# A transformer layer with retention, sparse-index attention and a gated MLP

A Trainium2 kernel in Tile, and a series of changes to it. Each change is traced through the code, then its result is given.

The kernel splits activations and weights into float32r high and low parts and forms each projection from three matmuls per slice of the contraction, which accumulate in PSUM tiles of tags `d` and `u`. It loads `xT` and `w0`, builds rotary tables, derives index queries and keys in the generator `index_rope`, and interleaves that generator, feature projections, top-k selection, token projections and retention through Python generators. Attention, the output mix, two layer norms and a gated MLP follow, with weights streamed through three-slot tags `raw`, `wh` and `wl`. The scheduler orders the engines by tracking reads and writes of tiles. A tile gets its slot at its first write, in code order within its tag.

## The inputs

The reference program's inputs, by name, type and shape:

~~~text
x: float32 [1, 512, 1024]
positions: int32 [1, 512]
w_in: float32 [1, 1024, 4168]
ret_gn_gain: float32 [1, 512]
w_out: float32 [1, 1024, 1024]
ln_mix_gain: float32 [1, 1024]
ln_mix_bias: float32 [1, 1024]
w_gate_up: float32 [1, 1024, 5632]
w_down: float32 [1, 2816, 1024]
ln_ffn_gain: float32 [1, 1024]
ln_ffn_bias: float32 [1, 1024]
~~~

## The kernel

This version passes the check below.

~~~python
import math
from contextlib import ExitStack
import numpy as np
import concourse.bass as bass
import concourse.tile as tile
from concourse import mybir
from concourse._compat import with_exitstack
F32 = mybir.dt.float32
F32R = mybir.dt.float32r
I32 = mybir.dt.int32
AF = mybir.ActivationFunctionType
ALU = mybir.AluOpType
P = 128
S = 512
D = 1024
KT = D // P
NB = S // P
FH = 2816
NF = FH // P
HEADS = 4
IH = 8
TOPK = 128
EPS = 1e-5
ALPHA = 2.0 ** 0.25
ATT_SCALE = 128.0 ** -0.5
IDX_SCALE = (64.0 ** -0.5) * float(np.float32(8.0 ** -0.5))
MASKED = -3.0e38
TAKEN = -3.4e38
TAKEN_EDGE = -3.35e38
NEG = -1.0e30
MAGIC = 12582912.0
TWO_PI = 2.0 * math.pi
MANUAL = False
BIG = TWO_PI * 4096.0
def _parts(value, cuts):
    out, rest = [], value
    for c in cuts:
        q = math.floor(rest / 2.0 ** c) * 2.0 ** c
        out.append(q)
        rest -= q
    return out, rest
BIG_PARTS, BIG_REST = _parts(BIG, (8, 1, -6, -13, -20))
PI_PARTS, PI_REST = _parts(TWO_PI, (-9, -21))
BIG_TAIL = BIG - BIG_PARTS[0] - BIG_PARTS[1] - BIG_PARTS[2]
@with_exitstack
def hybrid_layer_kernel(ctx: ExitStack, tc: tile.TileContext, xT, x, pos, w0, wf, wt, wo,
                        wgu, wd, gng, lmg, lmb, lfg, lfb, ident_d, cols_d, masks_d, decay_d, out):
    nc = tc.nc
    V, A, G, T = nc.vector, nc.scalar, nc.gpsimd, nc.tensor
    const = ctx.enter_context(tc.tile_pool(name="const", bufs=1))
    big = ctx.enter_context(tc.tile_pool(name="big", bufs=1))
    wp = ctx.enter_context(tc.tile_pool(name="wp", bufs=3))
    tp = ctx.enter_context(tc.tile_pool(name="tp", bufs=14))
    sp = ctx.enter_context(tc.tile_pool(name="sp", bufs=6))
    if MANUAL:
        ctx.enter_context(tc.manual_schedule())
    psp = ctx.enter_context(tc.tile_pool(name="psp", bufs=4, space=bass.MemoryType.PSUM))
    def psd(name):
        return psp.tile([P, 512], F32, tag="d", name=name)
    def psu(name):
        return psp.tile([P, 512], F32, tag="u", name=name)
    def tmp(name, dt=F32):
        return tp.tile([P, 512], dt, tag="t", name=name)
    def unit(tag, name, dt=F32):
        return big.tile([P, 4, S], dt, tag=tag, name=name)
    def dma(dst, src):
        nc.sync.dma_start(dst, src)
    def row(v, n):
        return bass.AP(tensor=v.tensor, offset=v.offset, ap=[[0, P], [1, n]])
    def split(eng_lo, hi, lo, src):
        A.copy(hi, src)
        eng_lo.tensor_tensor(lo, src, hi.bitcast(F32), op=ALU.subtract)
    def mm3(acc, lh, ll, rh, rl, first, last):
        T.matmul(acc, lhsT=lh, rhs=rh, start=first, stop=False)
        T.matmul(acc, lhsT=lh, rhs=rl, start=False, stop=False)
        T.matmul(acc, lhsT=ll, rhs=rh, start=False, stop=last)
    xh2 = [unit(f"X{i}", f"xh{i}", F32R) for i in range(2)]
    xl2 = [unit(f"X{2 + i}", f"xl{i}", F32R) for i in range(2)]
    xh = [xh2[kt // 4][:, kt % 4] for kt in range(KT)]
    xl = [xl2[kt // 4][:, kt % 4] for kt in range(KT)]
    cols = const.tile([P, 4], F32, name="cols")
    pos_i = tp.tile([P, S], I32, tag="t", name="pos_i")
    w0r, xr = [], []
    for kt in range(KT):
        r = wp.tile([P, 640], F32, tag="raw", name=f"w0r{kt}")
        q = tmp(f"xr{kt}")
        nc.scalar.dma_start(q, xT[kt]) if kt == 0 else dma(q, xT[kt])
        dma(r, w0[kt])
        w0r.append(r)
        xr.append(q)
        if kt == 1:
            dma(cols, cols_d)
            dma(pos_i, row(pos, S))
    ident = const.tile([P, P], F32, name="ident")
    masks = const.tile([P, 2, P], F32, name="masks")
    dma(ident, ident_d)
    dma(masks, masks_d)
    tables = unit("s7", "tables")
    CT, ST, CI, SI = (tables[:, i] for i in range(4))
    def rotary_tables():
        ang = tmp("ang")
        rr = tmp("rr")
        hh = tmp("hh")
        kk = tmp("kk")
        V.tensor_copy(rr, pos_i)
        V.tensor_scalar(ang, rr, cols[:, 0:1], None, op0=ALU.mult)
        V.tensor_scalar(hh, ang, 1.0 / BIG, MAGIC, op0=ALU.mult, op1=ALU.add)
        V.tensor_scalar(hh, hh, MAGIC, None, op0=ALU.subtract)
        def sub_mul(dst, mult, const_, src):
            V.scalar_tensor_tensor(dst, in0=mult, scalar=-const_, in1=src, op0=ALU.mult, op1=ALU.add)
        for c in BIG_PARTS[:3]:
            sub_mul(ang, hh, c, ang)
        sub_mul(rr, hh, BIG_TAIL, ang)
        V.tensor_scalar(kk, rr, 1.0 / TWO_PI, MAGIC, op0=ALU.mult, op1=ALU.add)
        V.tensor_scalar(kk, kk, MAGIC, None, op0=ALU.subtract)
        sub_mul(ang, kk, PI_PARTS[0], ang)
        sub_mul(ang, hh, BIG_PARTS[3], ang)
        sub_mul(ang, hh, BIG_PARTS[4], ang)
        sub_mul(ang, kk, PI_PARTS[1], ang)
        sub_mul(ang, hh, BIG_REST, ang)
        sub_mul(ang, kk, PI_REST, ang)
        V.tensor_scalar(kk, ang, 1.0 / TWO_PI, MAGIC, op0=ALU.mult, op1=ALU.add)
        V.tensor_scalar(kk, kk, MAGIC, None, op0=ALU.subtract)
        sub_mul(ang, kk, TWO_PI, ang)
        A.activation(ST, ang, AF.Sin, scale=cols[:, 1:2])
        A.activation(rr, ang, AF.Abs)
        A.activation(CT, rr, AF.Sin, scale=-1.0, bias=cols[:, 2:3])
        for q in range(4):
            nc.scalar.dma_start(CI[32 * q:32 * q + 32], CT[0:64:2])
            nc.scalar.dma_start(SI[32 * q:32 * q + 32], ST[64 * (q // 2):64 * (q // 2) + 64:2])
    acc0 = [psd(f"acc0_{i}") for i in range(4)] + [psu("acc0_4")]
    for kt in range(KT):
        wh = wp.tile([P, 640], F32R, tag="wh", name=f"w0h{kt}")
        wl = wp.tile([P, 640], F32R, tag="wl", name=f"w0l{kt}")
        if kt == 0:
            V.tensor_copy(wh, w0r[kt])
            A.copy(xh[kt], xr[kt])
            V.tensor_tensor(wl, w0r[kt], wh.bitcast(F32), op=ALU.subtract)
            G.tensor_tensor(xl[kt], xr[kt], xh[kt].bitcast(F32), op=ALU.subtract)
        else:
            split(V if kt % 2 else G, xh[kt], xl[kt], xr[kt])
            split(V, wh, wl, w0r[kt])
        if kt == 1:
            rotary_tables()
        for p, (a, b) in enumerate(((wh, xh), (wl, xh), (wh, xl))):
            for i in range(5):
                o = 0 if i == 0 else P
                T.matmul(acc0[i][:, o:], lhsT=a[:, i * P:i * P + P], rhs=b[kt][:, o:],
                         start=(kt == 0 and p == 0), stop=(kt == KT - 1 and p == 2))
    def rope(dst, src, ct, st, lo=0):
        t1 = tmp("rt1")
        t2 = tmp("rt2")
        n = slice(lo, S)
        V.tensor_tensor(t1[:, n], src[:, n], ct[:, n], op=ALU.mult)
        V.tensor_tensor(t2[0:64, n], src[64:128, n], st[64:128, n], op=ALU.mult)
        V.tensor_tensor(t2[64:128, n], src[0:64, n], st[0:64, n], op=ALU.mult)
        if dst is not None:
            G.tensor_tensor(dst, t1[:, n], t2[:, n], op=ALU.add)
        return t1, t2
    M = S - P
    qa = big.tile([P, 4, M], F32R, tag="s4", name="qa")
    qb = big.tile([P, 4, M], F32R, tag="s5", name="qb")
    ql = big.tile([P, 4, M], F32R, tag="s6", name="ql")
    kk3 = big.tile([P, 3, S], F32R, tag="s8", name="kk3")
    kh, kl = kk3[:, 0], (kk3[:, 1], kk3[:, 2])
    iwr = tmp("iwr")
    iw = const.tile([P, NB, IH], F32, name="iw")
    def index_rope():
        G.memset(kk3[:, 1:].bitcast(F32), 0.0)
        A.activation(iwr, acc0[0], AF.Copy, scale=IDX_SCALE)
        t1, t2 = rope(None, acc0[0], CI, SI)
        ks = tmp("ks")
        G.tensor_tensor(ks, t1, t2, op=ALU.add)
        for b in (0, 64):
            for i in range(2):
                d = slice(b + 32 * i, b + 32 * i + 32)
                s = slice(b, b + 32)
                A.copy(kh[d], ks[s])
            V.tensor_tensor(kl[0][s], ks[s], kh[s].bitcast(F32), op=ALU.subtract)
            V.tensor_tensor(kl[1][d], ks[s], kh[s].bitcast(F32), op=ALU.subtract)
        yield
        for i in range(4):
            qs = tmp("qs")
            rope(qs[:, P:], acc0[1 + i], CI, SI, P)
            A.copy(qa[:, i], qs[:, P:])
            A.copy(qb[:, i], qs[:, P:])
            G.tensor_tensor(ql[:, i], qs[:, P:], qa[:, i].bitcast(F32), op=ALU.subtract)
            yield
        nc.gpsimd.dma_start(qa[32:64].bitcast(F32), ql[0:32].bitcast(F32))
        nc.gpsimd.dma_start(qa[96:128].bitcast(F32), ql[64:96].bitcast(F32))
        nc.gpsimd.dma_start(qb[0:32].bitcast(F32), ql[32:64].bitcast(F32))
        nc.gpsimd.dma_start(qb[64:96].bitcast(F32), ql[96:128].bitcast(F32))
        iwp = psu("iwp")
        for j in range(1, NB):
            T.transpose(iwp[:, j * P:(j + 1) * P], iwr[:, j * P:(j + 1) * P], ident)
        A.copy(iw[:, 1:], iwp.rearrange("p (j c) -> p j c", c=P)[:, 1:, 32:32 + IH])
        yield
    stream = []
    for c in range(8):
        stream.append((wf[c], "GG"))
        if c == 7:
            stream += [(wt[1, i], "GG") for i in range(2)]
    stream += [(wt[g, i], "GG") for g in (2, 0) for i in range(2)]
    for pair in range(2):
        stream += [(wo[c], "VG") for c in range(4)]
    stream += [(wgu[f], "VV") for f in range(NF)]
    stream += [(wd[c], "VV") for c in range(NF // 2)]
    ready, taken, raws = [], [0], {}
    def prepare():
        k = len(ready)
        if k >= 2 * len(stream):
            return
        src, engs = stream[k // 2]
        if k % 2 == 0:
            raws[0] = wp.tile([P, 2, 1024], F32, tag="raw", name=f"raw{k // 2}")
            dma(raws[0], src)
        h = wp.tile([P, 1024], F32R, tag="wh", name=f"wh{k}")
        l = wp.tile([P, 1024], F32R, tag="wl", name=f"wl{k}")
        split(V if engs[k % 2] == "V" else G, h, l, raws[0][:, k % 2])
        ready.append((h, l))
    def weight(ahead=2):
        k = taken[0]
        taken[0] += 1
        while len(ready) < min(k + 1 + ahead, 2 * len(stream)):
            prepare()
        return ready[k]
    akT = unit("s0", "akT")
    aqT = unit("s1", "aqT")
    rkT = unit("s2", "rkT")
    rqT = unit("s3", "rqT")
    feats = [akT, aqT, rkT, rqT]
    gnb = const.tile([P, S], F32, name="gnb")
    dma(gnb, row(gng, S))
    def proj_feature(c):
        for i in range(2):
            h, l = weight()
            acc = psd(f"pf{c}_{i}")
            for kt in range(KT):
                cs = slice(kt * P, kt * P + P)
                mm3(acc, h[:, cs], l[:, cs], xh[kt], xl[kt], kt == 0, kt == KT - 1)
            rope(feats[c // 2][:, 2 * (c % 2) + i], acc, CT, ST)
            yield
    tok = {}
    def proj_token(g):
        tok[g] = unit(("s4", "s5", "s6")[g], ("av", "rv", "grg")[g])
        accs = [psd(f"pt{g}_{b}") for b in range(NB)]
        for c in range(4):
            h, l = weight()
            for b in range(NB):
                bs = slice(b * P, b * P + P)
                for k in range(2):
                    kt = 2 * c + k
                    ks = slice(k * S, k * S + S)
                    mm3(accs[b], xh[kt][:, bs], xl[kt][:, bs], h[:, ks], l[:, ks], kt == 0, kt == KT - 1)
                if c == 3:
                    if g == 2:
                        sg = tmp("sg")
                        A.activation(sg, accs[b], AF.Silu)
                        G.tensor_tensor(tok[g][:, b], sg, gnb, op=ALU.mult)
                    else:
                        A.copy(tok[g][:, b], accs[b])
            yield
    score = unit("s9", "score")
    def logits(j):
        n = (j + 1) * P
        acc = score[:, j]
        qs = slice((j - 1) * P, j * P)
        for h in range(IH):
            lp = psu(f"lg{j}_{h}")
            q = (qa, qb)[h % 2][:, h // 2, qs]
            T.matmul(lp[:, :n], lhsT=q, rhs=kh[:, :n], start=True, stop=False)
            T.matmul(lp[:, :n], lhsT=q, rhs=kl[h % 2][:, :n], start=False, stop=True)
            rl = tmp("rl")
            A.activation(rl[:, :n], lp[:, :n], AF.Relu)
            wcol = iw[:, j, h:h + 1]
            if h == 0:
                V.tensor_scalar(acc[:, :n], rl[:, :n], wcol, 0.0, op0=ALU.mult, op1=ALU.add)
            else:
                V.scalar_tensor_tensor(acc[:, :n], in0=rl[:, :n], scalar=wcol, in1=acc[:, :n], op0=ALU.mult, op1=ALU.add)
        d = slice(j * P, n)
        V.tensor_tensor(acc[:, d], acc[:, d], masks[:, 0], op=ALU.add)
    def topk(j):
        n = (j + 1) * P
        a = score[:, j, :n]
        for it in range(TOPK // 8):
            m8 = sp.tile([P, 8], F32, tag="m8", name="m8")
            V.max(m8, a)
            V.match_replace(out=a, in_to_replace=m8, in_values=a, imm_value=TAKEN)
            yield
        V.tensor_scalar(a, a, TAKEN_EDGE, NEG, op0=ALU.is_gt, op1=ALU.mult)
        yield
    def chain(*its):
        for it in its:
            yield from it
    def interleave(main, *sides):
        credit = [0.0] * len(sides)
        for _ in main:
            for i, (it, ratio) in enumerate(sides):
                credit[i] += ratio
                while credit[i] >= 1.0 and next(it, "end") != "end":
                    credit[i] -= 1.0
    def drain(it):
        for _ in it:
            pass
    half = const.tile([P, 4], F32, name="half")
    G.memset(half, -0.5)
    def rstd_of(var, n):
        e = sp.tile([P, 4], F32, tag="ve", name="ve")
        r = sp.tile([P, 4], F32, tag="rs", name="rs")
        V.tensor_scalar(e[:, :n], var, EPS, None, op0=ALU.add)
        G.tensor_tensor(r[:, :n], e[:, :n], half[:, :n], op=ALU.pow)
        return r
    mixt = {}
    def put_mix(g, b, src):
        bs = slice(b * P, b * P + P)
        s3 = src.rearrange("p (k c) -> p k c", c=P)
        mh, ml = mixt[g]
        A.copy(mh[:, :, bs], s3)
        V.tensor_tensor(ml[:, :, bs], s3, mh[:, :, bs].bitcast(F32), op=ALU.subtract)
    rt = {}
    def ret_score(b, h):
        sc = psu(f"rs{b}_{h}")
        n = (b + 1) * P
        for d in range(b + 1):
            j = b - d
            T.matmul(sc[:, d * P:(d + 1) * P], lhsT=rkT[:, h, j * P:(j + 1) * P],
                     rhs=rqT[:, h, b * P:(b + 1) * P], start=True, stop=True)
        st = tmp("rst")
        V.tensor_tensor(st[:, :n], sc[:, :n], rt["decay"][:, h, :n], op=ALU.mult)
        rt[b, h] = st
    def ret_inner(b, h):
        if h == 0:
            rt[b] = psu(f"ri{b}")
        hs = slice(h * P, h * P + P)
        for d in range(b + 1):
            T.matmul(rt[b][:, hs], lhsT=rt[b, h][:, d * P:(d + 1) * P], rhs=tok[1][:, b - d, hs],
                     start=(d == 0), stop=(d == b))
    def ret_norm(b):
        st = sp.tile([P, 4, 6], F32, tag="st", name="st")
        mv = sp.tile([P, 4, 2], F32, tag="mv", name="mv")
        for h in range(HEADS):
            V.bn_stats(st[:, h], rt[b][:, h * P:(h + 1) * P])
        for h in range(HEADS):
            V.bn_aggr(mv[:, h], st[:, h])
        r = rstd_of(mv[:, :, 1], 4)
        z = tmp("rz")
        for h in range(HEADS):
            hs = slice(h * P, h * P + P)
            V.tensor_scalar(z[:, hs], rt[b][:, hs], mv[:, h, 0:1], r[:, h:h + 1], op0=ALU.subtract, op1=ALU.mult)
        rt[b] = z
    def ret_gate(b):
        zz = tmp("rzz")
        V.tensor_tensor(zz, rt[b], tok[2][:, b], op=ALU.mult)
        zp = psu(f"rz{b}")
        for h in range(HEADS):
            hs = slice(h * P, h * P + P)
            T.transpose(zp[:, hs], zz[:, hs], ident)
        put_mix(0, b, zp)
    def retention():
        units = [(b, h) for b in range(NB) for h in range(HEADS)]
        for i in range(len(units) + 1):
            if i < len(units):
                ret_score(*units[i])
            if i >= 1:
                ret_inner(*units[i - 1])
                if units[i - 1][1] == HEADS - 1:
                    ret_norm(units[i - 1][0])
            yield
    at = {}
    def att_score(b, h):
        n = (b + 1) * P
        sc = psu(f"as{b}_{h}")
        T.matmul(sc[:, :n], lhsT=aqT[:, h, b * P:n], rhs=akT[:, h, :n], start=True, stop=True)
        bias = masks[:, 1] if b == 0 else score[:, b, :n]
        st = tmp("ast")
        mx = sp.tile([P, 4], F32, tag="mx", name="mx")
        V.tensor_tensor_reduce(out=st[:, :n], in0=sc[:, :n], in1=bias, scale=1.0, scalar=-3.0e38,
                               op0=ALU.add, op1=ALU.max, accum_out=mx[:, 0:1])
        V.tensor_scalar(mx[:, 1:2], mx[:, 0:1], -ATT_SCALE, None, op0=ALU.mult)
        e = tmp("ae")
        A.activation(e[:, :n], st[:, :n], AF.Exp, scale=ATT_SCALE, bias=mx[:, 1:2], accum_out=mx[:, 2:3])
        V.reciprocal(mx[:, 3:4], mx[:, 2:3])
        p = tmp("ap")
        V.tensor_scalar(p[:, :n], e[:, :n], mx[:, 3:4], None, op0=ALU.mult)
        at[b, h] = p
    def att_tr(b, h):
        n = (b + 1) * P
        pt = psu(f"apt{b}_{h}")
        for j in range(b + 1):
            js = slice(j * P, j * P + P)
            T.transpose(pt[:, js], at[b, h][:, js], ident)
        pts = tmp("apts")
        A.copy(pts[:, :n], pt[:, :n])
        at[b, h] = pts
    def att_pv(b, h):
        if h == 0:
            at[b] = psu(f"ao{b}")
        hs = slice(h * P, h * P + P)
        for j in range(b + 1):
            T.matmul(at[b][:, hs], lhsT=tok[0][:, j, hs], rhs=at[b, h][:, j * P:(j + 1) * P],
                     start=(j == 0), stop=(j == b))
        if h == HEADS - 1:
            put_mix(1, b, at[b])
    def scores(b):
        for h in range(HEADS):
            att_score(b, h)
    def values(b):
        for i in range(HEADS + 1):
            if i < HEADS:
                att_tr(b, i)
            if i >= 1:
                att_pv(b, i - 1)
    ir = index_rope()
    next(ir)
    interleave(chain(*[proj_feature(c) for c in range(4)]), (ir, 1.0))
    drain(ir)
    for j in range(1, NB):
        logits(j)
    tk = chain(topk(1), topk(2), topk(3))
    interleave(chain(*[proj_feature(c) for c in range(4, 8)], proj_token(1)), (tk, 3.0))
    rt["decay"] = unit("s7", "decay")
    dma(rt["decay"], decay_d)
    mixt[0] = unit("s8", "mrh", F32R), unit("s10", "mrl", F32R)
    rets = retention()
    interleave(proj_token(2), (tk, 3.0), (rets, 2.0))
    interleave(proj_token(0), (tk, 3.0), (rets, 2.3))
    drain(tk)
    drain(rets)
    mixt[1] = unit("X0", "mah", F32R), unit("X1", "mal", F32R)
    x1p = [big.tile([P, 2, D], F32, tag=f"X{2 + i}", name=f"x1_{i}") for i in range(2)]
    x1 = [x1p[b // 2][:, b % 2] for b in range(NB)]
    gb = big.tile([P, 2, D], F32, tag="s2", name="gbm")
    for b in range(NB):
        dma(x1[b], x[b * P:(b + 1) * P])
    for i, v in enumerate((lmg, lmb)):
        dma(gb[:, i], row(v, D))
    def norm(y, halves, g, store=None):
        st = sp.tile([P, 2, 6], F32, tag="lst", name="lst")
        mv = sp.tile([P, 2], F32, tag="lmv", name="lmv")
        for i in range(2):
            cs = slice(i * S, i * S + S)
            V.scalar_tensor_tensor(y[:, cs], in0=y[:, cs], scalar=ALPHA, in1=halves[i], op0=ALU.mult, op1=ALU.add)
            V.bn_stats(st[:, i], y[:, cs])
        V.bn_aggr(mv, st)
        r = rstd_of(mv[:, 1:2], 1)
        for i in range(2):
            cs = slice(i * S, i * S + S)
            V.scalar_tensor_tensor(y[:, cs], in0=y[:, cs], scalar=mv[:, 0:1], in1=g[:, 0, cs], op0=ALU.subtract, op1=ALU.mult)
        for i in range(2):
            cs = slice(i * S, i * S + S)
            V.scalar_tensor_tensor(y[:, cs], in0=y[:, cs], scalar=r[:, 0:1], in1=g[:, 1, cs], op0=ALU.mult, op1=ALU.add)
            if store is not None:
                dma(store[:, cs], y[:, cs])
    yh = [unit(t, f"yh{i}", F32R) for i, t in enumerate(("s3", "s5"))]
    yl = [unit(t, f"yl{i}", F32R) for i, t in enumerate(("s6", "s7"))]
    def turn(b):
        bs = slice(b * P, b * P + P)
        for i in range(2):
            tr = psu(f"tr{b}_{i}")
            for k in range(4):
                T.transpose(tr[:, k * P:(k + 1) * P], x1[b][:, (4 * i + k) * P:(4 * i + k + 1) * P], ident)
            s3 = tr.rearrange("p (k c) -> p k c", c=P)
            A.copy(yh[i][:, :, bs], s3)
            V.tensor_tensor(yl[i][:, :, bs], s3, yh[i][:, :, bs].bitcast(F32), op=ALU.subtract)
    accm = {}
    def mix_part(pair, g):
        bl = (2 * pair, 2 * pair + 1)
        if g == 0:
            for b in bl:
                accm[b] = [psd(f"mx{b}_{i}") for i in range(2)]
        mh, ml = mixt[g]
        ws = []
        def go(k, b):
            bs = slice(b * P, b * P + P)
            while len(ws) <= k:
                ws.append(weight(0 if len(ws) == 3 else 1 if len(ws) == 2 else 2))
            h, l = ws[k]
            for i in range(2):
                cs = slice(i * S, i * S + S)
                mm3(accm[b][i], mh[:, k, bs], ml[:, k, bs], h[:, cs], l[:, cs], g == 0 and k == 0, g == 1 and k == 3)
        if g == 0:
            for k in range(4):
                for b in bl:
                    go(k, b)
                yield
        else:
            for k in range(2):
                for b in bl:
                    go(k, b)
            yield
            for b in bl:
                for k in range(2, 4):
                    go(k, b)
                norm(x1[b], accm[b], gb)
                yield
    scores(0)
    ret_gate(0)
    ret_gate(1)
    m = mix_part(0, 0)
    next(m)
    scores(1)
    next(m)
    values(0)
    ret_gate(2)
    next(m)
    scores(2)
    next(m)
    values(1)
    ret_gate(3)
    drain(m)
    m = mix_part(0, 1)
    next(m)
    values(2)
    next(m)
    scores(3)
    drain(m)
    m = mix_part(1, 0)
    next(m)
    turn(0)
    next(m)
    values(3)
    next(m)
    turn(1)
    drain(m)
    drain(mix_part(1, 1))
    gf = big.tile([P, 2, D], F32, tag="s9", name="gbf")
    for i, v in enumerate((lfg, lfb)):
        dma(gf[:, i], row(v, D))
    hu = [unit(t, f"hu{i}") for i, t in enumerate(("s0", "s1", "s4", "s8", "s10", "X0"))]
    def hT(f):
        return hu[f // 4][:, f % 4]
    def gate_up(f, parts):
        ws, accs = [], []
        for i in range(2):
            ws.append(weight(1))
            accs.append((psd if f % 2 else psu)(f"gu{f}_{i}"))
        for lo, hi in parts:
            ts = slice(lo, hi)
            for i in range(2):
                h, l = ws[i]
                for kt in range(KT):
                    cs = slice(kt * P, kt * P + P)
                    mm3(accs[i][:, ts], h[:, cs], l[:, cs], yh[kt // 4][:, kt % 4, ts], yl[kt // 4][:, kt % 4, ts],
                        kt == 0, kt == KT - 1)
            yield
        sg = tmp("fg")
        A.activation(sg, accs[0], AF.Silu)
        V.tensor_tensor(hT(f), sg, accs[1], op=ALU.mult)
    first = [gate_up(f, ((0, 256), (256, 512))) for f in range(1)]
    for g in first:
        next(g)
    turn(2)
    turn(3)
    for g in first:
        drain(g)
    for f in range(1, NF):
        drain(gate_up(f, ((0, S),)))
    accd = [[(psu, psd)[b % 2](f"dn{b}_{i}") for i in range(2)] for b in range(NB)]
    LATE = 3
    late = []
    for c in range(NF // 2):
        for i in range(2):
            f = 2 * c + i
            h, l = weight(2 if f < NF - LATE else 0)
            th = tmp("th", F32R)
            tl = tmp("tl", F32R)
            split(V, th, tl, hT(f))
            if f >= NF - LATE:
                late.append((f, h, l, th, tl))
                continue
            for b in range(NB):
                bs = slice(b * P, b * P + P)
                for n in range(2):
                    cs = slice(n * S, n * S + S)
                    mm3(accd[b][n], th[:, bs], tl[:, bs], h[:, cs], l[:, cs], f == 0, False)
    for b in range(NB):
        bs = slice(b * P, b * P + P)
        for n in range(2):
            cs = slice(n * S, n * S + S)
            for f, h, l, th, tl in late:
                mm3(accd[b][n], th[:, bs], tl[:, bs], h[:, cs], l[:, cs], False, f == NF - 1)
        norm(x1[b], accd[b], gf, out[b * P:(b + 1) * P])
def _constants():
    inv = (10000.0 ** (-np.arange(0, 128, 2) / 128.0)).astype(np.float32)
    cols = np.zeros((P, 4), np.float32)
    cols[:, 0] = np.concatenate([inv, inv])
    cols[:64, 1] = 1.0
    cols[64:, 1] = -1.0
    cols[:, 2] = np.float32(math.pi / 2)
    q = np.arange(P)[:, None]
    k = np.arange(P)[None, :]
    masks = np.zeros((P, 2, P), np.float32)
    masks[:, 0] = np.where(k <= q, 0.0, MASKED)
    masks[:, 1] = np.where(k <= q, 0.0, NEG)
    i = np.arange(S)[None, :]
    j = np.arange(P)[:, None]
    decay = np.zeros((P, HEADS, S), np.float32)
    for h in range(HEADS):
        g = 1.0 - 2.0 ** (-5.0 - h)
        decay[:, h] = np.where(i >= j, g ** np.maximum(i - j, 0) * 128.0 ** -0.5, 0.0)
    return np.eye(P, dtype=np.float32), cols, masks, decay
def _layout(x, positions, w_in, ret_gn_gain, w_out, ln_mix_gain, ln_mix_bias, w_gate_up, w_down,
            ln_ffn_gain, ln_ffn_bias):
    x2 = x[0]
    w = w_in[0]
    rq, rk, rv, rg, aq, ak, av = (w[:, 512 * i:512 * i + 512] for i in range(7))
    iq, ik, iw = w[:, 3584:4096], w[:, 4096:4160], w[:, 4160:4168]
    w0 = np.zeros((D, 640), w.dtype)
    w0[:, 0:32] = ik[:, :32]
    w0[:, 32:40] = iw
    w0[:, 64:96] = ik[:, 32:]
    w0[:, 128:] = iq.reshape(D, 4, 2, 2, 32).transpose(0, 1, 3, 2, 4).reshape(D, 512)
    wf = np.stack([ak, aq, rk, rq]).reshape(4, KT, P, 2, 2, P).transpose(0, 3, 2, 4, 1, 5).reshape(8, P, 2, KT * P)
    wt = np.stack([av, rv, rg]).reshape(3, 2, 4, P, 512).transpose(0, 1, 3, 2, 4)
    wo = w_out[0].reshape(4, 2, P, D).transpose(0, 2, 1, 3)
    wgu = w_gate_up[0].reshape(KT, P, 2, NF, P).transpose(3, 1, 2, 0, 4).reshape(NF, P, 2, KT * P)
    wd = w_down[0].reshape(NF // 2, 2, P, D).transpose(0, 2, 1, 3)
    return [("xT", x2.T.reshape(KT, P, S)), ("x", x2), ("pos", positions[0]), ("w0", w0.reshape(KT, P, 640)),
            ("wf", wf), ("wt", wt), ("wo", wo), ("wgu", wgu), ("wd", wd), ("gng", ret_gn_gain[0]),
            ("lmg", ln_mix_gain[0]), ("lmb", ln_mix_bias[0]), ("lfg", ln_ffn_gain[0]), ("lfb", ln_ffn_bias[0])]
def kernel(**inputs):
    import concourse.bacc as _bacc
    from concourse.bass_utils import run_bass_kernel_spmd as _run
    named = _layout(**{k: np.asarray(v) for k, v in inputs.items()})
    named += list(zip(("ident", "cols", "masks", "decay"), _constants()))
    nc = _bacc.Bacc("TRN2", target_bir_lowering=False, num_devices=1)
    arrays, args = {}, []
    for name, a in named:
        a = np.ascontiguousarray(a)
        arrays[f"in_{name}_dram"] = a
        args.append(nc.dram_tensor(f"in_{name}_dram", a.shape, mybir.dt.from_np(a.dtype), kind="ExternalInput").ap())
    args.append(nc.dram_tensor("out_0_dram", (S, D), F32, kind="ExternalOutput").ap())
    with tile.TileContext(nc) as tc:
        hybrid_layer_kernel(tc, *args)
    r = _run(nc, [arrays], core_ids=[0])
    return r.results[0]["out_0_dram"].reshape(1, S, D)
~~~

## The check

Each version is built for the chip and then run in the instruction-level simulator with its race detector on. The run must end, and the outputs must be finite and agree with the reference within bounds. A version can fail by a data race (a PSUM bank conflict among them), a semaphore race, a deadlock, NaN or inf, wrong values, a read of memory that it has not written, or a refusal by the build. The simulator fills memory that was never written with NaN and refuses most reads of bytes that still belong to an earlier tile. Tile gives a tile its slot at its first write; tiles of one tag take their slots in the order in which the code first writes them, while other ready work may be reordered; a deadlock over slots is found when the kernel is built.

## Change 1, to the kernel above

~~~diff
--- before.py
+++ after.py
@@ -30,7 +30,7 @@
 NEG = -1.0e30
 MAGIC = 12582912.0
 TWO_PI = 2.0 * math.pi
-MANUAL = False
+MANUAL = True
 BIG = TWO_PI * 4096.0
 def _parts(value, cuts):
     out, rest = [], value
@@ -167,32 +167,34 @@
     iw = const.tile([P, NB, IH], F32, name="iw")
     def index_rope():
         G.memset(kk3[:, 1:].bitcast(F32), 0.0)
+        for i in range(4):
+            qs = tmp("qs")
+            rope(qs[:, P:], acc0[1 + i], CI, SI, P)
+            yield
+            A.copy(qa[:, i], qs[:, P:])
+            A.copy(qb[:, i], qs[:, P:])
+            G.tensor_tensor(ql[:, i], qs[:, P:], qa[:, i].bitcast(F32), op=ALU.subtract)
+            yield
+        for d, s in ((qa[32:64], ql[0:32]), (qa[96:128], ql[64:96]), (qb[0:32], ql[32:64]), (qb[64:96], ql[96:128])):
+            nc.gpsimd.dma_start(d.bitcast(F32), s.bitcast(F32))
         A.activation(iwr, acc0[0], AF.Copy, scale=IDX_SCALE)
         t1, t2 = rope(None, acc0[0], CI, SI)
         ks = tmp("ks")
         G.tensor_tensor(ks, t1, t2, op=ALU.add)
+        yield
         for b in (0, 64):
+            s = slice(b, b + 32)
             for i in range(2):
                 d = slice(b + 32 * i, b + 32 * i + 32)
-                s = slice(b, b + 32)
                 A.copy(kh[d], ks[s])
+            yield
             V.tensor_tensor(kl[0][s], ks[s], kh[s].bitcast(F32), op=ALU.subtract)
             V.tensor_tensor(kl[1][d], ks[s], kh[s].bitcast(F32), op=ALU.subtract)
-        yield
-        for i in range(4):
-            qs = tmp("qs")
-            rope(qs[:, P:], acc0[1 + i], CI, SI, P)
-            A.copy(qa[:, i], qs[:, P:])
-            A.copy(qb[:, i], qs[:, P:])
-            G.tensor_tensor(ql[:, i], qs[:, P:], qa[:, i].bitcast(F32), op=ALU.subtract)
-            yield
-        nc.gpsimd.dma_start(qa[32:64].bitcast(F32), ql[0:32].bitcast(F32))
-        nc.gpsimd.dma_start(qa[96:128].bitcast(F32), ql[64:96].bitcast(F32))
-        nc.gpsimd.dma_start(qb[0:32].bitcast(F32), ql[32:64].bitcast(F32))
-        nc.gpsimd.dma_start(qb[64:96].bitcast(F32), ql[96:128].bitcast(F32))
+            yield
         iwp = psu("iwp")
         for j in range(1, NB):
             T.transpose(iwp[:, j * P:(j + 1) * P], iwr[:, j * P:(j + 1) * P], ident)
+        yield
         A.copy(iw[:, 1:], iwp.rearrange("p (j c) -> p j c", c=P)[:, 1:, 32:32 + IH])
         yield
     stream = []
@@ -230,7 +232,22 @@
     rqT = unit("s3", "rqT")
     feats = [akT, aqT, rkT, rqT]
     gnb = const.tile([P, S], F32, name="gnb")
-    dma(gnb, row(gng, S))
+    def const_loads():
+        dma(ident, ident_d)
+        dma(masks, masks_d)
+        dma(gnb, row(gng, S))
+    pending = []
+    def settle():
+        while pending:
+            pending.pop(0)()
+    def dense(items, evac, group=8):
+        for n, item in enumerate(items):
+            item()
+            if n == 0:
+                settle()
+            if n % group == group - 1:
+                yield
+        pending.append(evac)
     def proj_feature(c):
         for i in range(2):
             h, l = weight()
~~~

The change sets `MANUAL` to True, reorders `index_rope` with more yields, moves the `gnb` load into `const_loads`, and defines `settle` and `dense`. Two things are to be checked: whether `gnb` is written before `proj_token(2)` reads it, and whether under `tc.manual_schedule()` every tile, the `w0r` tiles of tag `raw` and the `pf` tiles of tag `d` included, gets a slot at its first write.

`gnb` has one write in the printed code, `dma(gnb, row(gng, S))`, which now stands inside `const_loads`, and no line calls that function. `proj_token(2)` still reads `gnb` in its `G.tensor_tensor`, so that read has no writer. Slots are settled at the build.

Under `tc.manual_schedule()` each queue keeps the order of the code. `raw` has three slots for eight `w0r` tiles. The readers of `w0r0` and `w0r1` stand before `rotary_tables()`, so `w0r3` and `w0r4` get their slots. `w0r5` needs the slot of `w0r2`, whose readers on A and V stand behind `rotary_tables()`. V's first line there is `V.tensor_copy(rr, pos_i)`. `rr` has tag `t`, and its turn comes after `xr6` and `xr7`. Their loads stand behind that of `w0r5` on the sync queue, so the circle is closed.

The `pf` tiles are no obstacle: the first `rope` reads out `acc0_1` before `pf0_0` is written. The build stops ahead of them.

Verdict: it deadlocks.

Result: the version deadlocked.

~~~text
DeadlockException: Deadlock detected!
Tile w0r5_103 (needed by I-106, InstDMACopy from kernel.py::67) is waiting for a slot of tag 'raw' of pool 'wp' (bufs=3); all of that tag's slots are held by w0r2_91, w0r3_95, w0r4_99.
If the tiles on a line above must be live at the same time, raise bufs= for their tag or give some of them another tag.
  line 650, in kernel: with tile.TileContext(nc) as tc:
~~~

## Change 2, to the kernel above

~~~diff
--- before.py
+++ after.py
@@ -126,8 +126,8 @@
         A.activation(rr, ang, AF.Abs)
         A.activation(CT, rr, AF.Sin, scale=-1.0, bias=cols[:, 2:3])
         for q in range(4):
-            nc.scalar.dma_start(CI[32 * q:32 * q + 32], CT[0:64:2])
-            nc.scalar.dma_start(SI[32 * q:32 * q + 32], ST[64 * (q // 2):64 * (q // 2) + 64:2])
+            dma(CI[32 * q:32 * q + 32], CT[0:64:2])
+            dma(SI[32 * q:32 * q + 32], ST[64 * (q // 2):64 * (q // 2) + 64:2])
     acc0 = [psd(f"acc0_{i}") for i in range(4)] + [psu("acc0_4")]
     for kt in range(KT):
         wh = wp.tile([P, 640], F32R, tag="wh", name=f"w0h{kt}")
~~~

The change issues the eight copies that fill `CI` and `SI` from `CT` and `ST` through `dma`, on the sync queue, instead of the scalar queue. Two things are to be checked: whether each copy still waits for the activations that write `CT` and `ST` and completes before `rope` reads `CI` and `SI`, and whether no load that `rotary_tables` needs sits behind those copies on the sync queue.

`ST` and `CT` are written by `A.activation`, and the eight copies read them. All four tables are slices of the tile `tables`, whose accesses are tracked whichever queue issues, so each copy waits for its activation. The first `rope` that reads `CI` and `SI` stands later, in `index_rope`, and V waits for the copies' semaphores. The Trainium skill's page "DMA: Bandwidth & Descriptors" states that the full 16 means all data has landed. Both sides are F32, so nothing casts on the sync queue.

`rotary_tables` reads `pos_i` and `cols`, loaded at `kt == 1`. Its four `t` tiles take their turn after `xr7`. `pos_i`, eight `xr` and those four need 13 of 14 slots, so no `xr` load waits for one. `w0r3` to `w0r7` do wait for `raw` slots, but with `MANUAL` False `xr6` and `xr7` may pass them, and the splits that free `raw` read neither `CI` nor `SI`. A copy is scheduled after its activations, hence after every load they need. None sits behind it.

Verdict: it passes the check.

Result: the version passed the check.

## Change 3, on top of change 2

~~~diff
--- before.py
+++ after.py
@@ -30,7 +30,6 @@
 NEG = -1.0e30
 MAGIC = 12582912.0
 TWO_PI = 2.0 * math.pi
-MANUAL = False
 BIG = TWO_PI * 4096.0
 def _parts(value, cuts):
     out, rest = [], value
@@ -52,8 +51,6 @@
     wp = ctx.enter_context(tc.tile_pool(name="wp", bufs=3))
     tp = ctx.enter_context(tc.tile_pool(name="tp", bufs=14))
     sp = ctx.enter_context(tc.tile_pool(name="sp", bufs=6))
-    if MANUAL:
-        ctx.enter_context(tc.manual_schedule())
     psp = ctx.enter_context(tc.tile_pool(name="psp", bufs=4, space=bass.MemoryType.PSUM))
     def psd(name):
         return psp.tile([P, 512], F32, tag="d", name=name)
@@ -186,44 +183,24 @@
             A.copy(qb[:, i], qs[:, P:])
             G.tensor_tensor(ql[:, i], qs[:, P:], qa[:, i].bitcast(F32), op=ALU.subtract)
             yield
-        nc.gpsimd.dma_start(qa[32:64].bitcast(F32), ql[0:32].bitcast(F32))
-        nc.gpsimd.dma_start(qa[96:128].bitcast(F32), ql[64:96].bitcast(F32))
-        nc.gpsimd.dma_start(qb[0:32].bitcast(F32), ql[32:64].bitcast(F32))
-        nc.gpsimd.dma_start(qb[64:96].bitcast(F32), ql[96:128].bitcast(F32))
+        dma(qa[32:64], ql[0:32])
+        dma(qa[96:128], ql[64:96])
+        dma(qb[0:32], ql[32:64])
+        dma(qb[64:96], ql[96:128])
         iwp = psu("iwp")
         for j in range(1, NB):
             T.transpose(iwp[:, j * P:(j + 1) * P], iwr[:, j * P:(j + 1) * P], ident)
         A.copy(iw[:, 1:], iwp.rearrange("p (j c) -> p j c", c=P)[:, 1:, 32:32 + IH])
         yield
-    stream = []
-    for c in range(8):
-        stream.append((wf[c], "GG"))
-        if c == 7:
-            stream += [(wt[1, i], "GG") for i in range(2)]
-    stream += [(wt[g, i], "GG") for g in (2, 0) for i in range(2)]
-    for pair in range(2):
-        stream += [(wo[c], "VG") for c in range(4)]
-    stream += [(wgu[f], "VV") for f in range(NF)]
-    stream += [(wd[c], "VV") for c in range(NF // 2)]
-    ready, taken, raws = [], [0], {}
-    def prepare():
-        k = len(ready)
-        if k >= 2 * len(stream):
-            return
-        src, engs = stream[k // 2]
-        if k % 2 == 0:
-            raws[0] = wp.tile([P, 2, 1024], F32, tag="raw", name=f"raw{k // 2}")
-            dma(raws[0], src)
-        h = wp.tile([P, 1024], F32R, tag="wh", name=f"wh{k}")
-        l = wp.tile([P, 1024], F32R, tag="wl", name=f"wl{k}")
-        split(V if engs[k % 2] == "V" else G, h, l, raws[0][:, k % 2])
-        ready.append((h, l))
-    def weight(ahead=2):
-        k = taken[0]
-        taken[0] += 1
-        while len(ready) < min(k + 1 + ahead, 2 * len(stream)):
-            prepare()
-        return ready[k]
+    def load_w(src, name):
+        r = wp.tile([P, 2, 1024], F32, tag="raw", name=f"{name}r")
+        dma(r, src)
+        return r
+    def split_w(eng, r, name):
+        h = wp.tile([P, 1024], F32R, tag="wh", name=f"{name}h")
+        l = wp.tile([P, 1024], F32R, tag="wl", name=f"{name}l")
+        split(eng, h, l, r)
+        return h, l
     akT = unit("s0", "akT")
     aqT = unit("s1", "aqT")
     rkT = unit("s2", "rkT")
@@ -232,8 +209,9 @@
     gnb = const.tile([P, S], F32, name="gnb")
     dma(gnb, row(gng, S))
     def proj_feature(c):
+        r = load_w(wf[c], f"wf{c}")
         for i in range(2):
-            h, l = weight()
+            h, l = split_w(G, r[:, i], f"wf{c}_{i}")
             acc = psd(f"pf{c}_{i}")
             for kt in range(KT):
                 cs = slice(kt * P, kt * P + P)
@@ -245,7 +223,9 @@
         tok[g] = unit(("s4", "s5", "s6")[g], ("av", "rv", "grg")[g])
         accs = [psd(f"pt{g}_{b}") for b in range(NB)]
         for c in range(4):
-            h, l = weight()
+            if c % 2 == 0:
+                r = load_w(wt[g, c // 2], f"wt{g}_{c}")
+            h, l = split_w(G, r[:, c % 2], f"wt{g}_{c}")
             for b in range(NB):
                 bs = slice(b * P, b * P + P)
                 for k in range(2):
@@ -470,10 +450,13 @@
                 accm[b] = [psd(f"mx{b}_{i}") for i in range(2)]
         mh, ml = mixt[g]
         ws = []
+        order = []
+        for c in range(2):
+            r = load_w(wo[2 * g + c], f"wo{pair}_{g}{c}")
+            for k in range(2):
+                ws.append(split_w(G if k else V, r[:, k], f"wo{pair}_{g}{c}{k}"))
         def go(k, b):
             bs = slice(b * P, b * P + P)
-            while len(ws) <= k:
-                ws.append(weight(0 if len(ws) == 3 else 1 if len(ws) == 2 else 2))
             h, l = ws[k]
             for i in range(2):
                 cs = slice(i * S, i * S + S)
@@ -530,9 +513,10 @@
     def hT(f):
         return hu[f // 4][:, f % 4]
     def gate_up(f, parts):
+        r = load_w(wgu[f], f"wg{f}")
         ws, accs = [], []
         for i in range(2):
-            ws.append(weight(1))
+            ws.append(split_w(V, r[:, i], f"wg{f}_{i}"))
             accs.append((psd if f % 2 else psu)(f"gu{f}_{i}"))
         for lo, hi in parts:
             ts = slice(lo, hi)
@@ -559,9 +543,10 @@
     LATE = 3
     late = []
     for c in range(NF // 2):
+        r = load_w(wd[c], f"wd{c}")
         for i in range(2):
             f = 2 * c + i
-            h, l = weight(2 if f < NF - LATE else 0)
+            h, l = split_w(V, r[:, i], f"wd{c}_{i}")
             th = tmp("th", F32R)
             tl = tmp("tl", F32R)
             split(V, th, tl, hT(f))
~~~

The change replaces the `weight` prefetch stream with `load_w` and `split_w` at each use, and moves the four `ql` copies to the sync queue without their bitcasts. Two things are to be checked: whether `mix_part`'s four splits ahead of `go` can proceed with three `wh` and `wl` slots, and whether a float32r-to-float32r DMA into `qa` and `qb` is allowed on that queue.

`mix_part` traces four `split_w` calls before any `go`, and `wh` and `wl` have three slots each. The first three splits fill them, and the fourth waits for the slots of `ws[0]`. After the split itself, those are read only by `go(0, b)` for the two blocks of `bl`, whose matmuls use the `mixt` tiles, the `accm` tiles and `ws[0]` and nothing of the fourth split. Other ready work may go ahead of a waiting split, so these matmuls run, the slots come free and the fourth split follows. This place holds.

`qa`, `qb` and `ql` are F32R tiles, and `dma` is `nc.sync.dma_start`. The line `dma(qa[32:64], ql[0:32])` therefore has float32r on both sides. The Trainium skill's page "DMA: Bandwidth & Descriptors" states that a float32r destination always casts, that only GpSimd may issue a casting DMA, and that this is enforced at build time. `next(ir)` ends at the first `yield`, four steps of `interleave` trace the four `qs` rounds, and the fifth reaches this line. The build ends there, before `mix_part` is traced.

Verdict: the build refuses it.

Result: the version was refused by the build.

~~~text
ValueError: only gpsimd can initiate dmas that cast (dtypes that differ, or float32r to float32r), but attempted to cast in_=AP(tensor=Tile(name='ql_327', shape=VecI64([128, 4, 384]), dtype=dt.float32r, base_partition=0, manual_sbuf_range=None, manual_base_name=None, donated_from=None), offset=0, ap=[[1536, 32], [384, 4], [1, 384]], const_val=None, runtime_checks=(), dep_tracking_offset=None) to out=AP(tensor=Tile(name='qa_325', shape=VecI64([128, 4, 384]), dtype=dt.float32r, base_partition=0, manual_sbuf_range=None, manual_base_name=None, donated_from=None), offset=49152, ap=[[1536, 32], [384, 4], [1, 384]], const_val=None, runtime_checks=(), dep_tracking_offset=None)
  line 395, in hybrid_layer_kernel: interleave(chain(*[proj_feature(c) for c in range(4)]), (ir, 1.0))
[cut]
~~~

## Change 4, on top of change 2

~~~diff
--- before.py
+++ after.py
@@ -30,7 +30,6 @@
 NEG = -1.0e30
 MAGIC = 12582912.0
 TWO_PI = 2.0 * math.pi
-MANUAL = False
 BIG = TWO_PI * 4096.0
 def _parts(value, cuts):
     out, rest = [], value
@@ -52,8 +51,6 @@
     wp = ctx.enter_context(tc.tile_pool(name="wp", bufs=3))
     tp = ctx.enter_context(tc.tile_pool(name="tp", bufs=14))
     sp = ctx.enter_context(tc.tile_pool(name="sp", bufs=6))
-    if MANUAL:
-        ctx.enter_context(tc.manual_schedule())
     psp = ctx.enter_context(tc.tile_pool(name="psp", bufs=4, space=bass.MemoryType.PSUM))
     def psd(name):
         return psp.tile([P, 512], F32, tag="d", name=name)
@@ -186,44 +183,24 @@
             A.copy(qb[:, i], qs[:, P:])
             G.tensor_tensor(ql[:, i], qs[:, P:], qa[:, i].bitcast(F32), op=ALU.subtract)
             yield
-        nc.gpsimd.dma_start(qa[32:64].bitcast(F32), ql[0:32].bitcast(F32))
-        nc.gpsimd.dma_start(qa[96:128].bitcast(F32), ql[64:96].bitcast(F32))
-        nc.gpsimd.dma_start(qb[0:32].bitcast(F32), ql[32:64].bitcast(F32))
-        nc.gpsimd.dma_start(qb[64:96].bitcast(F32), ql[96:128].bitcast(F32))
+        dma(qa[32:64].bitcast(F32), ql[0:32].bitcast(F32))
+        dma(qa[96:128].bitcast(F32), ql[64:96].bitcast(F32))
+        dma(qb[0:32].bitcast(F32), ql[32:64].bitcast(F32))
+        dma(qb[64:96].bitcast(F32), ql[96:128].bitcast(F32))
         iwp = psu("iwp")
         for j in range(1, NB):
             T.transpose(iwp[:, j * P:(j + 1) * P], iwr[:, j * P:(j + 1) * P], ident)
         A.copy(iw[:, 1:], iwp.rearrange("p (j c) -> p j c", c=P)[:, 1:, 32:32 + IH])
         yield
-    stream = []
-    for c in range(8):
-        stream.append((wf[c], "GG"))
-        if c == 7:
-            stream += [(wt[1, i], "GG") for i in range(2)]
-    stream += [(wt[g, i], "GG") for g in (2, 0) for i in range(2)]
-    for pair in range(2):
-        stream += [(wo[c], "VG") for c in range(4)]
-    stream += [(wgu[f], "VV") for f in range(NF)]
-    stream += [(wd[c], "VV") for c in range(NF // 2)]
-    ready, taken, raws = [], [0], {}
-    def prepare():
-        k = len(ready)
-        if k >= 2 * len(stream):
-            return
-        src, engs = stream[k // 2]
-        if k % 2 == 0:
-            raws[0] = wp.tile([P, 2, 1024], F32, tag="raw", name=f"raw{k // 2}")
-            dma(raws[0], src)
-        h = wp.tile([P, 1024], F32R, tag="wh", name=f"wh{k}")
-        l = wp.tile([P, 1024], F32R, tag="wl", name=f"wl{k}")
-        split(V if engs[k % 2] == "V" else G, h, l, raws[0][:, k % 2])
-        ready.append((h, l))
-    def weight(ahead=2):
-        k = taken[0]
-        taken[0] += 1
-        while len(ready) < min(k + 1 + ahead, 2 * len(stream)):
-            prepare()
-        return ready[k]
+    def load_w(src, name):
+        r = wp.tile([P, 2, 1024], F32, tag="raw", name=f"{name}r")
+        dma(r, src)
+        return r
+    def split_w(eng, r, name):
+        h = wp.tile([P, 1024], F32R, tag="wh", name=f"{name}h")
+        l = wp.tile([P, 1024], F32R, tag="wl", name=f"{name}l")
+        split(eng, h, l, r)
+        return h, l
     akT = unit("s0", "akT")
     aqT = unit("s1", "aqT")
     rkT = unit("s2", "rkT")
@@ -232,8 +209,9 @@
     gnb = const.tile([P, S], F32, name="gnb")
     dma(gnb, row(gng, S))
     def proj_feature(c):
+        r = load_w(wf[c], f"wf{c}")
         for i in range(2):
-            h, l = weight()
+            h, l = split_w(G, r[:, i], f"wf{c}_{i}")
             acc = psd(f"pf{c}_{i}")
             for kt in range(KT):
                 cs = slice(kt * P, kt * P + P)
@@ -245,7 +223,9 @@
         tok[g] = unit(("s4", "s5", "s6")[g], ("av", "rv", "grg")[g])
         accs = [psd(f"pt{g}_{b}") for b in range(NB)]
         for c in range(4):
-            h, l = weight()
+            if c % 2 == 0:
+                r = load_w(wt[g, c // 2], f"wt{g}_{c}")
+            h, l = split_w(G, r[:, c % 2], f"wt{g}_{c}")
             for b in range(NB):
                 bs = slice(b * P, b * P + P)
                 for k in range(2):
@@ -411,7 +391,6 @@
             if i >= 1:
                 att_pv(b, i - 1)
     ir = index_rope()
-    next(ir)
     interleave(chain(*[proj_feature(c) for c in range(4)]), (ir, 1.0))
     drain(ir)
     for j in range(1, NB):
@@ -470,10 +449,13 @@
                 accm[b] = [psd(f"mx{b}_{i}") for i in range(2)]
         mh, ml = mixt[g]
         ws = []
+        order = []
+        for c in range(2):
+            r = load_w(wo[2 * g + c], f"wo{pair}_{g}{c}")
+            for k in range(2):
+                ws.append(split_w(G if k else V, r[:, k], f"wo{pair}_{g}{c}{k}"))
         def go(k, b):
             bs = slice(b * P, b * P + P)
-            while len(ws) <= k:
-                ws.append(weight(0 if len(ws) == 3 else 1 if len(ws) == 2 else 2))
             h, l = ws[k]
             for i in range(2):
                 cs = slice(i * S, i * S + S)
@@ -530,9 +512,10 @@
     def hT(f):
         return hu[f // 4][:, f % 4]
     def gate_up(f, parts):
+        r = load_w(wgu[f], f"wg{f}")
         ws, accs = [], []
         for i in range(2):
-            ws.append(weight(1))
+            ws.append(split_w(V, r[:, i], f"wg{f}_{i}"))
             accs.append((psd if f % 2 else psu)(f"gu{f}_{i}"))
         for lo, hi in parts:
             ts = slice(lo, hi)
@@ -559,9 +542,10 @@
     LATE = 3
     late = []
     for c in range(NF // 2):
+        r = load_w(wd[c], f"wd{c}")
         for i in range(2):
             f = 2 * c + i
-            h, l = weight(2 if f < NF - LATE else 0)
+            h, l = split_w(V, r[:, i], f"wd{c}_{i}")
             th = tmp("th", F32R)
             tl = tmp("tl", F32R)
             split(V, th, tl, hT(f))
~~~

The change replaces the `weight` stream with `load_w` and `split_w`, moves the `ql` copies to the sync queue, and drops `next(ir)` before the first `interleave`. Two things are to be checked: whether `pf0_0` can get a `d` slot from `acc0` given the order of first writes in tag `t`, and whether `mix_part`'s four splits ahead of `go` can proceed with three `wh` and `wl` slots.

The first step of `interleave` now traces `proj_feature(0)` to its first `yield`: matmuls into `pf0_0`, then `rope`, which writes `rt1` and `rt2` of tag `t` from `pf0_0`. Only after that does `ir` begin. Tag `d` has four slots, all held by `acc0_0` to `acc0_3`. Their only readers are in `index_rope`: `A.activation(iwr, acc0[0], AF.Copy, scale=IDX_SCALE)` and the `rope` calls. Each of these writes `iwr`, `rt1` or `rt2`, all of tag `t`.

Tiles of `t` are first written in code order, so `iwr` and the later `rt1` and `rt2` wait for the `rt1` made from `pf0_0`. That write waits for the matmuls into `pf0_0`, these wait for a `d` slot, and the slot waits for the readers of `acc0`. The circle closes however many of the 14 `t` slots are free.

`mix_part` has three `wh` and `wl` slots for four splits. Of the four, `go(0, b)` needs only `ws[0]` and frees its slots for the fourth, so that place holds. The build deadlocks at `pf0_0`.

Verdict: it deadlocks.

Result: the version deadlocked.

~~~text
DeadlockException: Deadlock detected!
Tile x1_0_1873 (needed by I-1876, InstDMACopy from kernel.py::64) is waiting for a slot of tag 'X2' of pool 'big' (bufs=1); all of that tag's slots are held by xl0_75.
Tile x1_1_1874 (needed by I-1878, InstDMACopy from kernel.py::64) is waiting for a slot of tag 'X3' of pool 'big' (bufs=1); all of that tag's slots are held by xl1_76.
Tile decay_1358 (needed by I-1359, InstDMACopy from kernel.py::64) is waiting for a slot of tag 's7' of pool 'big' (bufs=1); all of that tag's slots are held by tables_117.
Tile pf0_0_346 (needed by I-347, InstMatmult from kernel.py::71) is waiting for a slot of tag 'd' of pool 'psp' (bufs=4); all of that tag's slots are held by acc0_0_118, acc0_1_119, acc0_2_120, acc0_3_121.
[cut]
~~~

## Change 5, to the kernel above

~~~diff
--- before.py
+++ after.py
@@ -30,7 +30,7 @@
 NEG = -1.0e30
 MAGIC = 12582912.0
 TWO_PI = 2.0 * math.pi
-MANUAL = False
+MANUAL = True
 BIG = TWO_PI * 4096.0
 def _parts(value, cuts):
     out, rest = [], value
~~~

The change sets `MANUAL` to True, so the kernel enters `tc.manual_schedule()` before opening `psp` and tracing its instructions. Two things are to be checked: whether the eight `w0r` loads can each get one of the three `raw` slots when their readers stand later in the code, and whether the `pf` tiles of tag `d` get slots that `index_rope` has released from `acc0` by then.

The load loop traces eight `w0r` loads before any reader, and `raw` has three slots. Under `tc.manual_schedule()` each queue follows the code. At `kt` 0 and 1 the readers of `w0r0` and `w0r1` run, and `w0r3` and `w0r4` take the two freed slots. `w0r5` then needs the slot of `w0r2`, whose readers at `kt` 2 stand behind `rotary_tables()` on both A and V.

V enters `rotary_tables` with `V.tensor_copy(rr, pos_i)`, the first write of `rr`, tag `t`. Room is not short there: `pos_i`, eight `xr` and four temporaries make 13 of 14. But `xr6` and `xr7` are written earlier in the code, so `rr` waits for them, and their loads stand behind that of `w0r5` on the sync queue. `w0r5` waits for `w0r2`, `w0r2` for `rr`, `rr` for `xr7`, and `xr7` for `w0r5`.

For tag `d`, `next(ir)` traces both the `iwr` activation and the `rope` that read `acc0_0`, so `pf0_0` would find that slot free. The build deadlocks before it.

Verdict: it deadlocks.

Result: the version deadlocked.

~~~text
DeadlockException: Deadlock detected!
Tile w0r5_103 (needed by I-106, InstDMACopy from kernel.py::67) is waiting for a slot of tag 'raw' of pool 'wp' (bufs=3); all of that tag's slots are held by w0r2_91, w0r3_95, w0r4_99.
If the tiles on a line above must be live at the same time, raise bufs= for their tag or give some of them another tag.
  line 633, in kernel: with tile.TileContext(nc) as tc:
~~~
